# A change to a kernel

A Trainium2 kernel in raw Bass. Each change is traced through the code before it is run; then its result is given, and at the end why.

## The inputs

From the reference program:

~~~python
D_MODEL = 1024
BATCH = 1
SEQ = 256
DEPTH = 2
GRID_W = 64
CTX_LEN = 256
D_INNER = 2 * D_MODEL
SSD_WIDTH = D_INNER // 2
SSD_HEAD_DIM = 64
SSD_HEADS = SSD_WIDTH // SSD_HEAD_DIM
SSD_GROUPS = 2
SSD_STATE = 128
SSD_TAPS = 5
SSD_CHUNK = 128
CONF_WIDTH = D_INNER // 4
CONF_TAPS = 31
SC_WIDTH = D_INNER // 4
SC_TAPS = 3
D_FF = 2816
N_MOD = 9
MACARON_WEIGHT = 0.5
EPS = 1e-6
GN = SSD_GROUPS * SSD_STATE
XBC_WIDTH = SSD_WIDTH + 2 * GN
SSD_IN = XBC_WIDTH + 2 * SSD_HEADS
IN_WIDTH = SSD_IN + SSD_WIDTH + 2 * CONF_WIDTH + 3 * SC_WIDTH
kernel_name = "hybrid_ssd_conformer_shortconv_dit_block"
_drawn_inputs = setup_inputs
def setup_inputs(seed: int = 0) -> dict:
    key = jax.random.key(seed)
    ks = iter(jax.random.split(key, 32))
    nrm = lambda shape, s: jax.random.normal(next(ks), shape, jnp.float32) * s
    L = DEPTH
    dt0 = jnp.exp(jax.random.uniform(next(ks), (L, 2, SSD_HEADS), jnp.float32, np.log(1e-3), np.log(1e-1)))
    return {
        'x': nrm((BATCH, SEQ, D_MODEL), 1.0),
        'c': nrm((BATCH, D_MODEL), 1.0),
        'ctx': nrm((BATCH, CTX_LEN, D_MODEL), 1.0),
        'c_ctx': nrm((D_MODEL,), 1.0),
        'w_mod': nrm((L, D_MODEL, N_MOD * D_MODEL), D_MODEL ** -0.5),
        'b_mod': nrm((L, N_MOD * D_MODEL), 0.02),
        'norm_pre': 1.0 + nrm((L, 3, D_MODEL), 0.05),
        'norm_post': 1.0 + nrm((L, 3, D_MODEL), 0.05),
        'ffn_w_gate': nrm((L, 2, D_MODEL, D_FF), D_MODEL ** -0.5),
        'ffn_w_up': nrm((L, 2, D_MODEL, D_FF), D_MODEL ** -0.5),
        'ffn_w_down': nrm((L, 2, D_FF, D_MODEL), D_FF ** -0.5),
        'w_in': nrm((L, D_MODEL, IN_WIDTH), D_MODEL ** -0.5),
        'ssd_conv_w': nrm((L, SSD_TAPS, XBC_WIDTH), SSD_TAPS ** -0.5),
        'ssd_conv_b': nrm((L, XBC_WIDTH), 0.02),
        'ssd_dt_bias': dt0 + jnp.log(-jnp.expm1(-dt0)),
        'ssd_a_log': jnp.log(jax.random.uniform(next(ks), (L, 2, SSD_HEADS), jnp.float32, 1.0, 16.0)),
        'ssd_d': 1.0 + nrm((L, SSD_HEADS), 0.1),
        'ssd_norm': 1.0 + nrm((L, SSD_WIDTH), 0.05),
        'conf_conv_w': nrm((L, CONF_TAPS, CONF_WIDTH), CONF_TAPS ** -0.5),
        'conf_conv_b': nrm((L, CONF_WIDTH), 0.02),
        'conf_ln_g': 1.0 + nrm((L, CONF_WIDTH), 0.05),
        'conf_ln_b': nrm((L, CONF_WIDTH), 0.02),
        'sc_conv_w': nrm((L, SC_TAPS, SC_WIDTH), SC_TAPS ** -0.5),
        'sc_conv_b': nrm((L, SC_WIDTH), 0.02),
        'w_out': nrm((L, D_INNER, D_MODEL), D_INNER ** -0.5),
    }
def setup_inputs(seed=0):
    import zlib
    import numpy as np
    out = dict(_drawn_inputs(seed))
    spreads = {}
    factors = {'ssd_conv_b': 7.398,
     'ssd_d': 6.263,
     'ssd_norm': 3.129,
     'conf_conv_b': 8.0,
     'conf_ln_g': 5.852,
     'conf_ln_b': 35.163,
     'sc_conv_b': 7.854,
     'ctx': 4.19}
    for name, (base, spread) in spreads.items():
        noise = np.random.default_rng([zlib.crc32(name.encode()), seed]).standard_normal(out[name].shape)
        drawn = base * np.exp(spread * noise) if base else spread * noise
        out[name] = jnp.asarray(drawn.astype(out[name].dtype))
    for name, factor in factors.items():
        out[name] = (out[name] * factor).astype(out[name].dtype)
    return out
~~~

## The kernel

This version passes the check below. Parts that the changes do not touch are left out, as marked.

~~~python
from contextlib import ExitStack
import concourse.bass as bass
from concourse import mybir
F32 = mybir.dt.float32
F32R = mybir.dt.float32r
BF16 = mybir.dt.bfloat16
ALU = mybir.AluOpType
ACT = mybir.ActivationFunctionType
P = 128
CTX = 256
TOK = 512
TT = TOK // P
# ... lines 13 to 17 left out
class Signal:
    def __init__(self, sem):
        self.sem, self.base, self.count = sem, 0, 0
    def inc(self, n=1):
        self.count += n
        return self.sem
    def at(self, k):
        return k + self.base if not isinstance(k, int) or k > 0 else self.base
    def landed(self, k):
        return 16 * k + self.base
    def own(self, but=0):
        return self.count - but
# ... lines 30 to 40 left out
        self.K, self.trips, self.fori = K, end - first, eng.Fori(first, end)
    def __enter__(self):
        self.before = [s.count for s in self.K.signals]
# ... lines 44 to 54 left out
def weight_hi(K, act, panel_k, slot, half, kn, nth):
    act.wait_ge(K.raw_full[slot].sem, K.raw_full[slot].landed(panel_k))
    act.wait_ge(K.half_done.sem, K.half_done.at(nth - 1))
    ins = K.nc.scalar.activation(K.wh[:, half, 0:kn, :], K.raw[:, slot, 0:kn, half * P:half * P + P],
                                              ACT.Copy)
    ins.then_inc(K.hi_done.inc(), 1)
def weight_lo(K, dve, slot, half, kn, nth):
    dve.wait_ge(K.hi_done.sem, K.hi_done.at(nth + 1))
    ins = K.nc.vector.tensor_tensor(K.wl[:, half, 0:kn, :], K.raw[:, slot, 0:kn, half * P:half * P + P],
                                                 r32(K.wh[:, half, 0:kn, :]), ALU.subtract)
    ins.then_inc(K.lo_done.inc(), 1)
def split_ahead_act(K, act):
    act.wait_ge(K.raw_full[0].sem, K.raw_full[0].own())
    act.wait_ge(K.half_done.sem, K.half_done.own())
    for half in range(2):
        ins = K.nc.scalar.activation(K.wh[:, half, :, :], K.raw[:, 0, :, half * P:half * P + P], ACT.Copy)
        ins.then_inc(K.hi_done.inc(), 1)
def split_ahead_dve(K, dve):
    for half in range(2):
        dve.wait_ge(K.hi_done.sem, K.hi_done.own(1 - half))
        ins = K.nc.vector.tensor_tensor(K.wl[:, half, :, :], K.raw[:, 0, :, half * P:half * P + P],
                                        r32(K.wh[:, half, :, :]), ALU.subtract)
        ins.then_inc(K.lo_done.inc(), 1)
def product_half(K, pe, bank, half, kn, xh, xl, tok, first, last, nth, ready=None, after_k=None):
    t0, tn = tok
    pe.wait_ge(K.lo_done.sem, K.lo_done.at(nth + 1))
# ... lines 81 to 86 left out
        ins = K.nc.tensor.matmul(bank[:, 0:tn], K.wl[:, half, k, :], h, start=False, stop=last and k == kn - 1)
# ... lines 88 to 96 left out
    ins = K.nc.scalar.activation(K.mod_split[:, 0], K.raw_mod[:, :, parity * P:parity * P + P], ACT.Copy)
# ... lines 98 to 100 left out
    ins = K.nc.vector.tensor_tensor(K.mod_split[:, 1], K.raw_mod[:, :, parity * P:parity * P + P],
                                                r32(K.mod_split[:, 0]), ALU.subtract)
# ... lines 103 to 109 left out
        ins = K.nc.tensor.matmul(out, cond, split[:, :, k, :], start=k == 0, stop=k == 7)
    ins.then_inc(K.mod_mm.inc(), 1)
def mod_row(K, dve, panel):
# ... lines 113 to 118 left out
    K.nc.vector.tensor_tensor(rows, rows, parts[:, 1], ALU.add).then_inc(K.mod_row.inc(), 1)
# ... lines 120 to 123 left out
        ins = K.nc.tensor.matmul(K.bank[7][:, 2 * t:2 * t + 2], K.rows[:, t * P:t * P + P], K.fold[:, :],
                                 start=True, stop=True)
# ... lines 126 to 129 left out
    ins = K.nc.vector.tensor_tensor(K.mod[:, layer, bass.ds(q, 2), :],
                                                  K.bank[7][:, 0:4].rearrange("p (q s) -> p q s", s=2), bias, ALU.add)
    ins.then_inc(K.mod_evac.inc(), 1)
def stats_pe(K, pe, src, tok, j, n, nth):
    pe.wait_ge(K.sq_ready.sem, K.sq_ready.at(nth + 1))
    for t in range(tok[1] // P):
        ins = K.nc.tensor.matmul(K.bank[5][:, t:t + 1], src[:, t * P:t * P + P], K.ones[:, 0:1],
                                 start=j == 0 and t == 0, stop=j == n - 1, skip_group_check=True)
    ins.then_inc(K.stat_done.inc(), 1)
def rstd_dve(K, dve, tok, width, stats, nth):
    n = tok[1] // P
    dve.wait_ge(K.stat_done.sem, K.stat_done.at(stats))
    ins = K.nc.vector.tensor_scalar(K.ms[:, 0:n], K.bank[5][:, 0:n], 1.0 / width, EPS, ALU.mult, ALU.add)
    ins.then_inc(K.dve_step.inc(), 1)
    dve.wait_ge(K.dve_step.sem, K.dve_step.own())
    K.nc.vector.reciprocal(K.ms[:, 0:n], K.ms[:, 0:n]).then_inc(K.ms_ready.inc(), 1)
    dve.wait_ge(K.rstd_ready.sem, K.rstd_ready.at(nth))
    ins = K.nc.vector.tensor_tensor(
              K.diag[:, 0:n, :], K.ident[:, :].unsqueeze(1).to_broadcast([P, n, P]),
              K.rstd[:, 0:n].unsqueeze(2).to_broadcast([P, n, P]), ALU.mult)
    ins.then_inc(K.diag_ready.inc(), 1)
def rstd_act(K, act, tok, nth):
    n = tok[1] // P
    act.wait_ge(K.ms_ready.sem, K.ms_ready.at(nth))
    K.nc.scalar.activation(K.rstd[:, 0:n], K.ms[:, 0:n], ACT.Sqrt).then_inc(K.rstd_ready.inc(), 1)
def rstd_pe(K, pe, tok, nth):
    n = tok[1]
    pe.wait_ge(K.diag_ready.sem, K.diag_ready.at(nth))
    ins = K.nc.tensor.matmul(K.bank[6][:, 0:n], K.ones[:, :],
                                           K.diag[:, 0:n // P, :].rearrange("p t n -> p (t n)"), start=True, stop=True)
    ins.then_inc(K.rb_ready.inc(), 1)
def next_rms_act(K, act, tok, stats, nth):
    t0, tn = tok
    for j in range(8):
        act.wait_ge(K.res_ready.sem, K.res_ready.at(j + 1))
        act.wait_ge(K.stat_done.sem, K.stat_done.at(stats + j - 1))
        ins = K.nc.scalar.activation(K.sq[:, j % 2, 0:tn], K.res[:, j, t0:t0 + tn], ACT.Square)
        ins.then_inc(K.sq_ready.inc(), 1)
    rstd_act(K, act, tok, nth)
def next_rms_pe(K, pe, tok, stats, nth):
    for j in range(8):
        stats_pe(K, pe, K.sq[:, j % 2, :], tok, j, 8, stats + j)
    rstd_pe(K, pe, tok, nth)
def next_rms_dve(K, dve, tok, stats, nth):
    rstd_dve(K, dve, tok, 1024, stats + 8, nth)
def prenorm_act(K, act, layer, which, tok, un_buf, uh):
    t0, tn = tok
    for j in range(8):
        un = un_buf[:, j % 2, :]
        act.wait_ge(K.un_ready.sem, K.un_ready.at(j + 1))
        for s in range(2):
            if s * CTX >= t0:
                a = s * CTX - t0
# ... lines 183 to 185 left out
        act.wait_ge(K.act_step.sem, K.act_step.own())
        K.nc.scalar.activation(uh[:, j, t0:t0 + tn], un[:, 0:tn], ACT.Copy).then_inc(K.uh_ready.inc(), 1)
def prenorm_dve(K, dve, layer, which, tok, un_buf, uh, ul):
    t0, tn = tok
    nc = K.nc
    def normed(j):
        dve.wait_ge(K.ul_ready.sem, K.ul_ready.own())
        ins = nc.vector.tensor_tensor(un_buf[:, j % 2, 0:tn], K.res[:, j, t0:t0 + tn], K.bank[6][:, 0:tn], ALU.mult)
        ins.then_inc(K.un_ready.inc(), 1)
    scale = K.mod[:, layer, 8 * (3 * which + 1):8 * (3 * which + 2), :]
    nc.vector.tensor_scalar(K.gain[:, :, :], scale, 1.0, None, ALU.add).then_inc(K.dve_step.inc(), 1)
    dve.wait_ge(K.dve_step.sem, K.dve_step.own())
    g = K.par[:, layer, 0, 72 + 8 * which:80 + 8 * which].unsqueeze(2).to_broadcast([P, 8, 2])
    nc.vector.tensor_tensor(K.gain[:, :, :], K.gain[:, :, :], g, ALU.mult).then_inc(K.dve_step.inc(), 1)
    dve.wait_ge(K.dve_step.sem, K.dve_step.own())
    normed(0)
    for j in range(8):
# ... lines 203 to 205 left out
        ins = nc.vector.tensor_tensor(ul[:, j, t0:t0 + tn], un_buf[:, j % 2, 0:tn], r32(uh[:, j, t0:t0 + tn]), ALU.subtract)
        ins.then_inc(K.ul_ready.inc(), 1)
def post_gain_dve(K, dve, layer, which, weight):
    nc = K.nc
    gate = K.mod[:, layer, 8 * (3 * which + 2):8 * (3 * which + 3), :]
    nc.vector.tensor_scalar(K.pgain[:, :, :], gate, weight, None, ALU.mult).then_inc(K.dve_step.inc(), 1)
    dve.wait_ge(K.dve_step.sem, K.dve_step.own())
    g = K.par[:, layer, 0, 96 + 8 * which:104 + 8 * which].unsqueeze(2).to_broadcast([P, 8, 2])
    nc.vector.tensor_tensor(K.pgain[:, :, :], K.pgain[:, :, :], g, ALU.mult).then_inc(K.pgain_ready.inc(), 1)
def post_tile_act(K, act, bank, j, tok, y, stats):
    t0, tn = tok
    if stats + j >= 2:
        act.wait_ge(K.stat_done.sem, K.stat_done.at(stats + j - 1))
    K.nc.scalar.activation(K.sq[:, j % 2, 0:tn], bank[:, 0:tn], ACT.Square).then_inc(K.sq_ready.inc(), 1)
    for s in range(2):
        if s * CTX >= t0:
# ... lines 222 to 240 stand in the diff
        self.K, self.w, self.parts, self.xh, self.xl, self.tok, self.xtok, self.y = K, w, parts, xh, xl, tok, xtok, y
        self.order = order
        self.halves, self.panels, self.stats, self.norms = halves, panels, stats, norms
# ... lines 244 to 253 left out
        K = self.K
# ... lines 255 to 265 left out
    def pe(self, pe, bank_free, before, ready):
        K, n = self.K, 0
        for p, (pair, part) in enumerate(self.order):
            k0 = self.kstart[part]
            for half in range(2):
# ... lines 271 to 284 left out
                if self.last[p] and pair >= 1:
                    stats_pe(K, pe, K.sq[:, half, :], self.tok, j - 2, 8, self.stats + j - 2)
                n += 1
        if self.mods:
            mod_fold(K, pe, (self.mod_h + self.mods) // 2 - 1)
        for j in (6, 7):
# ... lines 291 to 297 stand in the diff
            p, half, h = n // 2, n % 2, self.mod_h + n
            if skip <= n < 2 * self.n_panels:
                weight_hi(K, act, self.panels + p // 2, p % 2, half, self.parts[self.order[p][1]], self.halves + n)
            if n == 0:
# ... lines 302 to 304 left out
            if n >= 2 and self.last[p - 1]:
                j = 2 * self.order[p - 1][0] + half
                act.wait_ge(K.half_done.sem, K.half_done.at(self.halves + n - 1))
                post_tile_act(K, act, K.bank[2 * (j // 2 % 2) + j % 2], j, self.tok, self.y, self.stats)
# ... lines 309 to 315 stand in the diff
            p, half, h = n // 2, n % 2, self.mod_h + n
            if skip <= n < 2 * self.n_panels:
                weight_lo(K, dve, p % 2, half, self.parts[self.order[p][1]], self.halves + n)
            if 1 <= n <= self.mods:
# ... lines 320 to 324 left out
                    self.mod_out(dve, (h - 1) // 2 - 2)
        if self.mods:
            for back in (2, 1):
                self.mod_out(dve, (self.mod_h + self.mods) // 2 - back)
# ... lines 329 to 335 stand in the diff
    nc = K.nc
    ff = which // 2
    w_gate, w_up, w_down = K.w_gate[layer, ff], K.w_up[layer, ff], K.w_down[layer, ff]
    w_mod = K.w_mod[mod_layer] if mod_layer is not None else None
    t0, tn = tok
    FT = K.d_ff // P
    pairs = FT // 2
    with ExitStack() as mem:
# ... lines 344 to 347 left out
        hh = mem.enter_context(nc.sbuf_tensor("hh" + tag, [P, FT, tn], F32R))
        hl = mem.enter_context(nc.sbuf_tensor("hl" + tag, [P, FT, tn], F32R))
# ... lines 350 to 355 left out
        out = OutProduct(K, w_down, (8, 8, FT - 16), [(pair, part) for pair in range(4) for part in range(3)], lambda k: hh[:, k, :], lambda k: hl[:, k, :], tok, (0, tn), y,
                         4 * pairs, pairs, 0, 1, bool(following), mods_down, 4 * pairs if mods_loop else 0, mod_layer,
                         mod_q + (4 * pairs if mods_loop else 0))
        block = mem.enter_context(nc.Block(no_gpsimd_drain=True))
        @block.sync
        def _(sp):
            def next_panels(i, gate, up):
                sp.wait_ge(K.lo_done.sem, K.lo_done.at(4 * i + 2))
                load_panel(K, sp, 0, *gate)
                if mods_loop:
                    load_mod(K, sp, w_mod, mod_q + 4 * i + 2, 2 * i + 1)
                sp.wait_ge(K.lo_done.sem, K.lo_done.at(4 * i + 4))
                load_panel(K, sp, 1, *up)
            if mods_loop:
                load_mod(K, sp, w_mod, mod_q, 0)
            with K.loop(sp, 0, pairs - 1) as i:
                next_panels(i, (panel_src(w_gate, 0, 8, 2 * P * i + 2 * P), 8), (panel_src(w_up, 0, 8, 2 * P * i + 2 * P), 8))
                if mods_loop:
                    load_mod(K, sp, w_mod, mod_q + 4 * i + 4, 2 * i + 2)
            next_panels(pairs - 1, out.src(0), out.src(1))
            out.sp(sp, following)
        @block.tensor
        def _(pe):
            def trip(i, first):
                for half in range(4):
                    if half % 2 == 0:
                        pe.wait_ge((K.silu_done, K.prod_done)[half // 2].sem, (K.silu_done, K.prod_done)[half // 2].at(2 * i))
                    product_half(K, pe, K.bank[half], half % 2, 8, lambda k: uh[:, k, :], lambda k: ul[:, k, :], tok,
                                 True, True, 4 * i + half, (K.ul_ready, 0) if first and half == 0 else None)
                    if mods_loop:
                        mod_mm(K, pe, 4 * i + half, half % 2, 2 * i + half // 2, K.mod_split)
                        if half % 2 and not (first and half == 1):
                            mod_fold(K, pe, 2 * i - 1 + half // 2)
            trip(0, True)
            with K.loop(pe, 1, pairs) as i:
                trip(i, False)
            def bank_free(pair):
# ... lines 393 to 398 stand in the diff
            def hidden_hi(f, at):
                act.wait_ge(K.prod_done.sem, K.prod_done.at(f + 1))
                ins = nc.scalar.activation(hh[:, bass.ds(f, 1), :].rearrange("p a n -> p (a n)"), hf[:, at, 0:tn], ACT.Copy)
                ins.then_inc(K.hh_done.inc(), 1)
            def silu(i, j):
                act.wait_ge(K.half_done.sem, K.half_done.at(4 * i + j + 1))
                act.wait_ge(K.prod_done.sem, K.prod_done.at(2 * i + j - 1))
                nc.scalar.activation(sil[:, j, 0:tn], K.bank[j][:, 0:tn], ACT.Silu).then_inc(K.silu_done.inc(), 1)
# ... lines 407 to 434 left out
        @block.vector
        def _(dve):
# ... lines 437 to 527 left out
def mix_in(K, M, layer, last, following):
# ... lines 529 to 534 left out
    with ExitStack() as mem:
        def sb(name, shape, dt=F32):
            return mem.enter_context(nc.sbuf_tensor(f"{name}_{layer}", shape, dt))
# ... lines 538 to 543 left out
        with ExitStack() as early:
            def sb_early(name, shape, dt=F32):
                return early.enter_context(nc.sbuf_tensor(f"{name}_{layer}", shape, dt))
# ... lines 547 to 571 left out
        block = mem.enter_context(nc.Block(no_gpsimd_drain=True))
# ... lines 573 to 577 left out
        def _(sp):
            src = K.w_in[layer][:, DT0:DT0 + 32].rearrange("(k p) n -> p k n", p=P)
            sp.dma_start(wdt[:, :, :], src).then_inc(K.dtw_in.inc(16), 16)
            for p in range(NH // 2):
                panel = w_in_panel(K, layer, p + 2) if p + 2 < NH // 2 else following[p + 2 - NH // 2]
                sp.wait_ge(K.lo_done.sem, K.lo_done.at(2 * p + 2))
                load_panel(K, sp, p % 2, *panel)
        @block.gpsimd
        def _(pool):
            for pad in (cpad, spc, spx, bpad):
                nc.gpsimd.memset(pad[:], 0.0).then_inc(K.pads_zero.inc(), 1)
            turns = states = 0
            for seq in plan.seqs:
                turns += CHUNKS
                for c, d in plan.states[seq]:
                    pool.wait_ge(K.decay_ready.sem, K.decay_ready.at(1))
                    pool.wait_ge(K.xd_ready.sem, K.xd_ready.at(4 * turns))
                    pool.wait_ge(K.state_mm.sem, K.state_mm.at(states))
                    for g in range(2):
                        heads = slice(GH * g, GH * g + GH)
                        ins = nc.gpsimd.tensor_tensor(xw[:, heads, :], xd[:, c, d, heads, :], bh(dec[:, 2 * seq + c, d, heads], GH), ALU.mult)
                        ins.then_inc(K.xw_ready.inc(), 1)
                    states += 1
        @block.tensor
        def _(pe):
            def scan_steps():
# ... lines 604 to 606 left out
                for seq in plan.seqs:
# ... lines 608 to 638 left out
                    for c in range(CHUNKS):
# ... lines 640 to 667 left out
                        for u in range(8):
# ... lines 669 to 681 left out
                            for i in range(4):
                                h = 4 * (u // 2) + i
                                ins = nc.tensor.matmul(K.bank[4 + g][:, (h - GH * g) * HD:(h - GH * g + 1) * HD], m[:, u % 2, i, :],
                                                       xd[:, c, u % 2, h, :], start=u % 4 == 0 and i == 0, stop=u % 4 >= 2,
                                                       skip_group_check=True)
# ... lines 687 to 737 left out
        def _(act):
# ... lines 739 to 772 left out
            for n in range(NH + 2):
# ... lines 774 to 778 left out
                if n >= 2:
# ... lines 780 to 793 left out
                    elif kind == "xbc":
                        if tile >= 2:
                            act.wait_ge(K.xbc_conv.sem, K.xbc_conv.at(tile - 1))
                        act.wait_ge(K.xbc_out.sem, K.xbc_out.own())
# ... lines 798 to 817 left out
                if n in (LN_SQ, LN_SQ + 1):
                    for t in (0, 1) if n == LN_SQ else (2, 3):
                        act.wait_ge(K.cent_ready.sem, K.cent_ready.at(t + 1))
                        act.wait_ge(K.stat_done.sem, K.stat_done.at(t - 1))
                        ins = nc.scalar.activation(K.sq[:, t % 2, 0:pn], conf[:, t, p0:p0 + pn], ACT.Square)
                        ins.then_inc(K.sq_ready.inc(), 1)
                if SCAN_AT < n <= Z_AT:
                    for _ in range(steps_per_half + (SCAN_LEAD if n == SCAN_AT + 1 else 0)):
                        next(scan, None)
                if n == Z_AT:
# ... lines 828 to 839 stand in the diff
            flat = lambda ap: ap.rearrange("p t d h -> p (t d h)")
            def scan_steps():
                dve.wait_ge(K.xbc_out.sem, K.xbc_out.at(XBC_T))
                turns = states = units = offs = gs = 0
                for seq in plan.seqs:
                    yield
                    for c in range(CHUNKS):
                        dve.wait_ge(K.xs_turned.sem, K.xs_turned.at(turns + 1))
                        for d in range(2):
                            for g in range(2):
                                ins = V.tensor_tensor(
                                    xd[:, c, d, GH * g:GH * g + GH, :], K.bank[4 + g][:, :].rearrange("p (h n) -> p h n", n=HD),
                                    bh(dt[:, 2 * seq + c, d, GH * g:GH * g + GH], GH), ALU.mult)
# ... lines 853 to 855 left out
                    for c, d in plan.states[seq]:
                        prev = plan.prev(seq, c, d)
                        target = mid if (c == 0) == (d == 0) else init
                        if prev:
                            dve.wait_ge(K.decay_ready.sem, K.decay_ready.at(1))
                            dve.wait_ge(K.st_ready.sem, K.st_ready.own())
                            ins = V.tensor_tensor(target[:, d, :, :], state[prev][:, d, :, :], bh(etot[:, 2 * seq + c, d, :], HEADS), ALU.mult)
                            ins.then_inc(K.dve_step.inc(), 1)
                            dve.wait_ge(K.dve_step.sem, K.dve_step.own())
                        dve.wait_ge(K.state_mm.sem, K.state_mm.at(states + 1))
                        for g in range(2):
                            half = target[:, d, GH * g:GH * g + GH, :].rearrange("p h n -> p (h n)")
                            ins = V.tensor_tensor(half, half, K.bank[2 + g][:, :], ALU.add) if prev else V.tensor_copy(half, K.bank[2 + g][:, :])
# ... lines 869 to 873 left out
                    for c in range(CHUNKS):
# ... lines 875 to 882 left out
                        def within(g):
                            y = ytm[:, GH * g:GH * g + GH, :].rearrange("p h n -> p (h n)")
                            dve.wait_ge(K.y_mm.sem, K.y_mm.at(units + 4 * g + 4))
                            dve.wait_ge(K.off_used.sem, K.off_used.own())
                            dve.wait_ge(K.dve_step.sem, K.dve_step.own())
                            V.tensor_tensor(y, y, K.bank[4 + g][:, :], ALU.add).then_inc(K.ytm_ready.inc(), 1)
                        yield
                        for u in range(8):
# ... lines 891 to 897 left out
                            if u // 2 % 2 < len(entering) and u % 2 == 1:
# ... lines 899 to 907 left out
                                if not first:
                                    dve.wait_ge(K.off_used.sem, K.off_used.own())
                                    V.tensor_tensor(y, y, tmp[:, :, :], ALU.add).then_inc(K.dve_step.inc(), 1)
# ... lines 911 to 921 left out
            def taps(tensors, steps, signal=None):
                for k in steps:
                    for i, (out, src, weights, bias) in enumerate(tensors):
                        if k == 0:
                            ins = nc.vector.tensor_scalar(out, src(k), weights(k), bias, ALU.mult, ALU.add)
                        else:
                            dve.wait_ge(K.dve_step.sem, K.dve_step.own(len(tensors) - 1 - (i if signal else 0)))
# ... lines 929 to 940 left out
            def conf_next(n):
                if conv and n > FIRST_VALUE[conv[0][0]] + 2:
                    pair, k = conv.pop(0)
                    if k == 0:
                        dve.wait_ge(K.dve_read.sem, K.dve_read.own())
                    conf_taps(pair, k)
            for n in range(NH + 2):
# ... lines 948 to 954 left out
                if n >= 2:
# ... lines 956 to 959 left out
                    if kind == "value" and tile >= 2:
                        dve.wait_ge(K.conv_done.sem, K.conv_done.own())
                        dve.wait_ge(K.dve_step.sem, K.dve_step.own())
# ... lines 963 to 982 left out
                    elif kind == "sc_b":
                        j, buf = tile, tile % 2
                        dve.wait_ge(K.dve_read.sem, K.dve_read.own())
# ... lines 986 to 989 left out
                        dve.wait_ge(K.dve_step.sem, K.dve_step.own())
# ... lines 991 to 997 left out
                if n == DT_AT + 3:
                    dve.wait_ge(K.dt_out.sem, K.dt_out.own())
                    raw = M.dt[:, :, :].rearrange("p t h -> p (t h)")
                    V.scalar_tensor_tensor(flat(t_abs[:]), raw, -1.0, raw, ALU.mult, ALU.max).then_inc(K.dt_abs.inc(), 1)
                    dve.wait_ge(K.dt_exp.sem, K.dt_exp.at(1))
                    V.tensor_scalar(flat(t_u[:]), flat(t_e[:]), 1.0, None, ALU.add).then_inc(K.dt_u.inc(), 1)
                    dve.wait_ge(K.dt_u.sem, K.dt_u.own())
                    V.tensor_scalar(flat(t_d[:]), flat(t_u[:]), -1.0, None, ALU.add).then_inc(K.dve_step.inc(), 1)
                    dve.wait_ge(K.dve_step.sem, K.dve_step.own())
                    V.tensor_scalar(flat(t_z[:]), flat(t_d[:]), 0.0, None, ALU.is_equal).then_inc(K.dve_step.inc(), 1)
                    dve.wait_ge(K.dve_step.sem, K.dve_step.own())
                    V.tensor_tensor(flat(t_d[:]), flat(t_d[:]), flat(t_z[:]), ALU.add).then_inc(K.dve_step.inc(), 1)
                    dve.wait_ge(K.dve_step.sem, K.dve_step.own())
                    V.reciprocal(flat(t_d[:]), flat(t_d[:])).then_inc(K.dve_step.inc(), 1)
                    dve.wait_ge(K.dve_step.sem, K.dve_step.own())
                    V.tensor_tensor(flat(t_d[:]), flat(t_d[:]), flat(t_e[:]), ALU.mult).then_inc(K.dve_step.inc(), 1)
                    dve.wait_ge(K.dve_step.sem, K.dve_step.own())
                    dve.wait_ge(K.dt_ln.sem, K.dt_ln.at(1))
                    V.tensor_tensor(flat(t_ln[:]), flat(t_ln[:]), flat(t_d[:]), ALU.mult).then_inc(K.dve_step.inc(), 1)
                    dve.wait_ge(K.dve_step.sem, K.dve_step.own())
                    V.tensor_tensor(flat(t_z[:]), flat(t_z[:]), flat(t_e[:]), ALU.mult).then_inc(K.dve_step.inc(), 1)
                    dve.wait_ge(K.dve_step.sem, K.dve_step.own())
                    V.tensor_tensor(flat(t_ln[:]), flat(t_ln[:]), flat(t_z[:]), ALU.add).then_inc(K.dve_step.inc(), 1)
                    dve.wait_ge(K.dve_step.sem, K.dve_step.own())
                    ins = V.scalar_tensor_tensor(flat(dt[:]), raw, 0.0, flat(t_ln[:]), ALU.max, ALU.add)
                    ins.then_inc(K.dve_step.inc(), 1)
                    dve.wait_ge(K.dve_step.sem, K.dve_step.own())
# ... lines 1025 to 1028 left out
                if n == DT_AT + 5:
                    dve.wait_ge(K.cum_ready.sem, K.cum_ready.at(1))
                    V.tensor_copy(flat(cum[:]), K.bank[4][:, 0:P]).then_inc(K.dve_step.inc(), 1)
                    dve.wait_ge(K.dve_step.sem, K.dve_step.own())
                    V.tensor_copy(flat(tot[:]), K.bank[4][:, P:2 * P]).then_inc(K.dve_step.inc(), 1)
                    dve.wait_ge(K.dve_step.sem, K.dve_step.own())
                    V.tensor_scalar(flat(neg[:]), flat(cum[:]), -1.0, None, ALU.mult).then_inc(K.dve_step.inc(), 1)
                    dve.wait_ge(K.dve_step.sem, K.dve_step.own())
# ... lines 1037 to 1059 left out
                if n >= 2 and HALVES[n - 2][0] == "z":
                    tile = HALVES[n - 2][1]
                    dve.wait_ge(K.act_read.sem, K.act_read.at(reads(n - 2, "act")))
                    dve.wait_ge(K.g_ready.sem, K.g_ready.own())
                    y = M.xbc[:, tile, p0:p0 + pn]
                    V.tensor_tensor(y, y, gate[:, tile % 2, 0:pn], ALU.mult).then_inc(K.z_used.inc(), 1)
                if n >= 2 and HALVES[n - 2][0] == "xbc":
# ... lines 1067 to 1069 left out
                    for k in (0, 1, 3, 4):
                        if k:
                            ins.then_inc(K.dve_step.inc(), 1)
                            dve.wait_ge(K.dve_step.sem, K.dve_step.own())
                        ins = nc.vector.scalar_tensor_tensor(view, bpad[:, t % 2, :, k:k + CTX], par[:, 2, 12 * k + t:12 * k + t + 1],
                                                             view, ALU.mult, ALU.add)
                    ins.then_inc(K.xbc_conv.inc(), 1)
            rstd_dve(K, dve, part, GRP_T * P, GRP_T, 1)
            dve.wait_ge(K.rb_ready.sem, K.rb_ready.at(1))
            for t in range(GRP_T):
                ins = nc.vector.tensor_tensor(conf[:, t, p0:p0 + pn], conf[:, t, p0:p0 + pn], K.bank[6][:, 0:pn], ALU.mult)
# ... lines 1081 to 1085 left out
def mix_out(K, M, layer, last, following):
    nc = K.nc
    tok = LATENT if last else FULL
    t0, tn = tok
    with ExitStack() as mem:
        def sb(name, shape, dt=F32):
            return mem.enter_context(nc.sbuf_tensor(f"{name}_{layer}", shape, dt))
# ... lines 1093 to 1096 left out
        block = mem.enter_context(nc.Block(no_gpsimd_drain=True))
        gain = K.par[:, layer, 2, 100:108]
        conv = lambda i: (M.yc if i < GRP_T else M.ys)[:, i % GRP_T, t0:t0 + tn]
        @block.sync
        def _(sp):
            out.sp(sp, following)
        @block.tensor
        def _(pe):
            def norm(n):
                if n in (1, 2):
                    for j in range(4 * n - 4, 4 * n):
                        stats_pe(K, pe, K.sq[:, j % 2, :], tok, j, 8, j)
# ... lines 1109 to 1114 stand in the diff
                nc.scalar.activation(xh[:, 8 + i, t0:t0 + tn], conv(i), ACT.Copy).then_inc(K.xh_ready.inc(), 1)
            for j in range(8):
                act.wait_ge(K.stat_done.sem, K.stat_done.at(j - 1))
                ins = nc.scalar.activation(K.sq[:, j % 2, 0:tn], M.xbc[:, j, t0:t0 + tn], ACT.Square)
                ins.then_inc(K.sq_ready.inc(), 1)
                if j == 3:
                    weight_hi(K, act, 0, 1, 0, 8, 2)
            rstd_act(K, act, tok, 1)
            weight_hi(K, act, 0, 1, 1, 8, 3)
            for j in range(8):
                act.wait_ge(K.yn_ready.sem, K.yn_ready.at(j + 1))
                ins = nc.scalar.activation(xh[:, j, t0:t0 + tn], M.xbc[:, j, t0:t0 + tn], ACT.Copy, scale=gain[:, j:j + 1])
                ins.then_inc(K.xh_ready.inc(), 1)
                if j in (0, 5):
                    weight_hi(K, act, 1, 0, j // 5, 8, 4 + j // 5)
            out.act(act, skip=6)
        @block.vector
        def _(dve):
            def normed(j):
                z = M.xbc[:, j, t0:t0 + tn]
                nc.vector.tensor_tensor(z, z, K.bank[6][:, 0:tn], ALU.mult).then_inc(K.yn_ready.inc(), 1)
            for i in range(8):
                dve.wait_ge(K.xh_ready.sem, K.xh_ready.at(i + 1))
                ins = nc.vector.tensor_tensor(xl[:, 8 + i, t0:t0 + tn], conv(i), r32(xh[:, 8 + i, t0:t0 + tn]), ALU.subtract)
                ins.then_inc(K.xl_ready.inc(), 1)
            post_gain_dve(K, dve, layer, 1, 1.0)
            weight_lo(K, dve, 1, 0, 8, 2)
            rstd_dve(K, dve, tok, 8 * P, 8, 1)
            weight_lo(K, dve, 1, 1, 8, 3)
            dve.wait_ge(K.rb_ready.sem, K.rb_ready.at(1))
            normed(0)
            for j in range(8):
                if j < 7:
                    normed(j + 1)
                if j in (0, 5):
                    weight_lo(K, dve, 0, j // 5, 8, 4 + j // 5)
                dve.wait_ge(K.xh_ready.sem, K.xh_ready.at(9 + j))
                dve.wait_ge(K.yn_ready.sem, K.yn_ready.at(j + 1))
                ins = nc.vector.scalar_tensor_tensor(xl[:, j, t0:t0 + tn], M.xbc[:, j, t0:t0 + tn], gain[:, j:j + 1],
                                                     r32(xh[:, j, t0:t0 + tn]), ALU.mult, ALU.subtract)
                ins.then_inc(K.xl_ready.inc(), 1)
            out.dve(dve, skip=6)
    K.end_phase()
def mixer(K, layer, last, following):
    nc = K.nc
    M = Kern()
    with ExitStack() as mem:
        def sb(name, shape, dt=F32):
            return mem.enter_context(nc.sbuf_tensor(f"{name}_{layer}", shape, dt))
# ... lines 1164 to 1171 left out
    I = K.inputs
# ... lines 1173 to 1188 left out
def opening(K, following):
    nc, I = K.nc, K.inputs
    L = K.layers
    with ExitStack() as mem:
# ... lines 1193 to 1197 left out
        block = mem.enter_context(nc.Block(no_gpsimd_drain=True))
# ... lines 1199 to 1203 left out
        def _(sp):
            sp.dma_start(cr[0:8, :], I["c_ctx"].rearrange("(a p) -> a p", p=P)).then_inc(K.cond_in.inc(16), 16)
            sp.dma_start(cr[8:16, :], I["c"][0].rearrange("(a p) -> a p", p=P)).then_inc(K.cond_in.inc(16), 16)
            for pack, row, src in param_rows(K, 0)[1::2]:
                sp.dma_start(pr[row:row + src.shape[0], pack, :], src).then_inc(K.params_in.inc(16), 16)
            for n in range(2):
                load_panel(K, sp, n, panel_src(K.w_mod[0], 0, 8, 2 * P * n), 8)
            for n in range(6):
                src = panel_src(K.w_mod[0], 0, 8, 2 * P * (n + 2))
                sp.dma_start(stage[:, n, :, :], src).then_inc(K.stage_full[n].inc(16), 16)
            for layer in range(1, L):
                for pack, row, src in param_rows(K, layer):
                    dst = pr[row:row + src.shape[0], layer * PACKS + pack, :]
                    sp.dma_start(dst, src).then_inc(K.params_late.inc(16), 16)
            for layer in range(L):
                row = I["ssd_d"][layer].rearrange("(o h) -> o h", o=1).to_broadcast([P, 16])
                sp.dma_start(K.dload[:, layer, :], row).then_inc(K.small_in.inc(16), 16)
                for src, dst in ((I["ssd_dt_bias"], K.dtb), (I["ssd_a_log"], K.alog)):
                    row = src[layer].rearrange("(o d) h -> o (d h)", o=1).to_broadcast([P, 32])
                    sp.dma_start(dst[:, layer, :], row).then_inc(K.small_in.inc(16), 16)
            for slot, panel in enumerate(following):
                sp.wait_ge(K.mod_lo.sem, K.mod_lo.at(2 + 2 * slot))
                load_panel(K, sp, slot, *panel)
        @block.gpsimd
        def _(pool):
            def select(out, pattern, base, mult, op, fill, after):
                pool.wait_ge(K.const_step.sem, after)
                return nc.gpsimd.affine_select(out=out, in_=out, compare_op=op, fill=fill, base=base,
                                               pattern=pattern, channel_multiplier=mult)
            nc.gpsimd.memset(K.ones[:, :], 1.0).then_inc(K.const_step.inc(), 1)
            nc.gpsimd.memset(K.ident[:, :], 0.0).then_inc(K.const_step.inc(), 1)
            nc.gpsimd.memset(K.tri[:, 0, :], 1.0).then_inc(K.const_step.inc(), 1)
            nc.gpsimd.memset(K.tri[:, 1, :], 1.0).then_inc(K.const_step.inc(), 1)
            nc.gpsimd.memset(K.mask[:, 0, :], 0.0).then_inc(K.const_step.inc(), 1)
            nc.gpsimd.memset(K.mask[:, 1, :], 0.0).then_inc(K.const_step.inc(), 1)
            nc.gpsimd.memset(K.identb[:, :], 0.0).then_inc(K.const_step.inc(), 1)
            nc.gpsimd.memset(K.cond[:, :].bitcast(F32), 0.0).then_inc(K.const_step.inc(), 1)
            nc.gpsimd.memset(K.fold[:, :], 0.0).then_inc(K.const_step.inc(), 1)
            n = K.const_step.count
            line = [[-1, P]]
            select(K.ident[:, :], line, 0, 1, ALU.not_equal, 1.0, n).then_inc(K.const_step.inc(), 1)
            select(K.identb[:, :], line, 0, 1, ALU.not_equal, 1.0, n).then_inc(K.const_step.inc(), 1)
            select(K.fold[:, :], [[-1, 2]], 0, 1, ALU.not_equal, 1.0, n).then_inc(K.const_step.inc(), 1)
            select(K.fold[:, :], [[-1, 2]], -2, 1, ALU.not_equal, 1.0, n + 3).then_inc(K.const_step.inc(), 1)
            for d, (step, mult) in enumerate((([[1, P]], -1), (line, 1))):
                select(K.tri[:, d, :], step, 0, mult, ALU.is_ge, 0.0, n).then_inc(K.const_step.inc(), 1)
                select(K.mask[:, d, :], step, 0, mult, ALU.is_ge, NEG, n).then_inc(K.const_step.inc(), 1)
        @block.tensor
        def _(pe):
            def params(layer):
                for n in range(PACKS):
                    rows = PACK_ROWS[n]
                    at = layer * PACKS + n
                    if layer:
                        pe.wait_ge(K.res_ready.sem, K.res_ready.at(8))
# ... lines 1259 to 1275 left out
            for j in range(8):
                if j >= 4:
                    pe.wait_ge(K.res_ready.sem, K.res_ready.at(j - 3))
# ... lines 1279 to 1290 left out
        def _(act):
# ... lines 1292 to 1312 left out
            act.wait_ge(K.act_step.sem, K.act_step.own())
# ... lines 1314 to 1317 left out
            for j in range(8):
                act.wait_ge(K.turn.sem, K.turn.at(2 + PACKS + j))
                nc.scalar.activation(K.res[:, j, :], K.bank[j % 4][:, :], ACT.Copy).then_inc(K.res_ready.inc(), 1)
            next_rms_act(K, act, FULL, 0, 1)
# ... lines 1322 to 1324 left out
            split_ahead_act(K, act)
        @block.vector
        def _(dve):
# ... lines 1328 to 1332 left out
            for h in range(16):
                if h == 8:
                    next_rms_dve(K, dve, FULL, 0, 1)
# ... lines 1336 to 1352 left out
def closing(K):
    nc = K.nc
    with ExitStack() as mem:
        ot = mem.enter_context(nc.sbuf_tensor("ot", [P, 2, 8 * P], F32))
# ... lines 1357 to 1362 stand in the diff
                        j = 4 * g + q
                        ins = nc.tensor.transpose(K.bank[2 * t + g][:, q * P:q * P + P],
                                                  K.res[:, j, CTX + t * P:CTX + t * P + P], K.ident[:, :])
                    ins.then_inc(K.turn.inc(), 1)
        @block.scalar
        def _(act):
            for n in range(4):
                act.wait_ge(K.turn.sem, K.turn.at(n + 1))
                ins = nc.scalar.activation(ot[:, n // 2, n % 2 * 512:n % 2 * 512 + 512], K.bank[n][:, :], ACT.Copy)
                ins.then_inc(K.turned.inc(), 1)
        @block.sync
        def _(sp):
            for t in range(2):
                sp.wait_ge(K.turned.sem, K.turned.at(2 * t + 2))
                sp.dma_start(K.out[0, t * P:(t + 1) * P, :], ot[:, t, :]).then_inc(K.stored.inc(16), 16)
            sp.wait_ge(K.stored.sem, K.stored.at(32))
    K.end_phase()
def hybrid_block(nc, inputs, out, stop=None):
    K = Kern()
    K.nc, K.inputs, K.out = nc, inputs, out
    K.stop = stop
    K.layers = inputs["w_mod"].shape[0]
    K.d_ff = inputs["ffn_w_gate"].shape[3]
    K.w_mod, K.w_gate, K.w_up, K.w_down = (inputs[n] for n in ("w_mod", "ffn_w_gate", "ffn_w_up", "ffn_w_down"))
    K.w_in, K.w_out = inputs["w_in"], inputs["w_out"]
    assert inputs["w_mod"].shape[1] == 8 * P and K.d_ff % (2 * P) == 0 and 16 * P < K.d_ff <= 24 * P
    L = K.layers
    with ExitStack() as ctx:
        def sb(name, shape, dt=F32):
            return ctx.enter_context(nc.sbuf_tensor(name, shape, dt))
        K.signals = []
        def signal(name):
            K.signals.append(Signal(ctx.enter_context(nc.semaphore(name))))
            return K.signals[-1]
        K.a_exp = signal("a_exp")
        K.act_read = signal("act_read")
        K.act_step = signal("act_step")
        K.b_ready = signal("b_ready")
        K.b_turned = signal("b_turned")
        K.cb_mm = signal("cb_mm")
        K.cb_ready = signal("cb_ready")
        K.cent_ready = signal("cent_ready")
        K.cond_in = signal("cond_in")
        K.cond_ready = signal("cond_ready")
        K.const_step = signal("const_step")
        K.conv_done = signal("conv_done")
        K.cum_read = signal("cum_read")
        K.cum_ready = signal("cum_ready")
        K.decay_ready = signal("decay_ready")
        K.diag_ready = signal("diag_ready")
        K.diff_ready = signal("diff_ready")
        K.dt_abs = signal("dt_abs")
        K.dt_exp = signal("dt_exp")
        K.dt_ln = signal("dt_ln")
        K.dt_out = signal("dt_out")
        K.dt_raw = signal("dt_raw")
        K.dt_ready = signal("dt_ready")
        K.dt_u = signal("dt_u")
        K.dtw_hi = signal("dtw_hi")
        K.dtw_in = signal("dtw_in")
        K.dtw_ready = signal("dtw_ready")
        K.dve_read = signal("dve_read")
        K.dve_step = signal("dve_step")
        K.e_ready = signal("e_ready")
        K.g_ready = signal("g_ready")
        K.half_done = signal("half_done")
        K.hh_done = signal("hh_done")
        K.hi_done = signal("hi_done")
        K.hl_done = signal("hl_done")
        K.ln_ready = signal("ln_ready")
        K.lo_done = signal("lo_done")
        K.m_ready = signal("m_ready")
        K.mean_ready = signal("mean_ready")
        K.mod_evac = signal("mod_evac")
        K.mod_fold = signal("mod_fold")
        K.mod_hi_done = signal("mod_hi_done")
        K.mod_lo = signal("mod_lo")
        K.mod_mm = signal("mod_mm")
        K.mod_row = signal("mod_row")
        K.mod_row_hi = signal("mod_row_hi")
        K.ms_ready = signal("ms_ready")
        K.off_mm = signal("off_mm")
        K.off_used = signal("off_used")
        K.pads_zero = signal("pads_zero")
        K.params_in = signal("params_in")
        K.params_late = signal("params_late")
        K.pgain_ready = signal("pgain_ready")
# ... lines 1450 to 1455 stand in the diff
        K.small_seen = signal("small_seen")
        K.sq_ready = signal("sq_ready")
        K.st_ready = signal("st_ready")
        K.stat_done = signal("stat_done")
        K.state_mm = signal("state_mm")
        K.stored = signal("stored")
        K.turn = signal("turn")
        K.turned = signal("turned")
        K.uh_ready = signal("uh_ready")
        K.ul_ready = signal("ul_ready")
# ... lines 1466 to 1484 left out
        K.res = sb("res", [P, 8, TOK])
# ... lines 1486 to 1539 left out
~~~

## The check

Each version is built for the chip and then run in the instruction-level simulator with its race detector on. The run must end, and the outputs must be finite and agree with the reference within bounds. A version can fail by a data race, a semaphore race, a deadlock, NaN or inf, wrong values, a read of memory that it has not written, or a refusal by the build. The simulator fills memory that was never written with NaN and refuses most reads of bytes that still belong to an earlier tile.

## Change 1, to the kernel above

~~~diff
--- before.py
+++ after.py
@@ -222,19 +222,49 @@
             a = s * CTX - t0
             ins = K.nc.scalar.activation(y[:, j, a:a + CTX], bank[:, a:a + CTX], ACT.Copy, scale=K.pgain[:, j, s:s + 1])
     ins.then_inc(K.y_ready.inc(), 1)
+POOL_TILES = 6
 def residual_dve(K, dve, tok, y, stats, nth):
     t0, tn = tok
     rstd_dve(K, dve, tok, 1024, stats, nth)
     dve.wait_ge(K.y_ready.sem, K.y_ready.at(8))
     dve.wait_ge(K.rb_ready.sem, K.rb_ready.at(nth))
-    for j in range(9):
-        if j < 8:
-            K.nc.vector.tensor_tensor(y[:, j, 0:tn], y[:, j, 0:tn], K.bank[6][:, 0:tn], ALU.mult).then_inc(K.dve_step.inc(), 1)
-        if j > 0:
-            i = j - 1
-            dve.wait_ge(K.dve_step.sem, K.dve_step.own(j < 8))
-            ins = K.nc.vector.tensor_tensor(K.res[:, i, t0:t0 + tn], K.res[:, i, t0:t0 + tn], y[:, i, 0:tn], ALU.add)
-            ins.then_inc(K.res_ready.inc(), 1)
+    for j in range(8):
+        K.nc.vector.tensor_tensor(y[:, j, 0:tn], y[:, j, 0:tn], K.bank[6][:, 0:tn], ALU.mult).then_inc(K.yr_ready.inc(), 1)
+    for j in range(POOL_TILES, 8):
+        dve.wait_ge(K.yr_ready.sem, K.yr_ready.at(j + 1))
+        ins = K.nc.vector.tensor_tensor(K.res[:, j, t0:t0 + tn], K.res[:, j, t0:t0 + tn], y[:, j, 0:tn], ALU.add)
+        ins.then_inc(K.res_tail.inc(), 1)
+def residual_pool(K, pool, tok, y):
+    t0, tn = tok
+    for j in range(POOL_TILES):
+        pool.wait_ge(K.yr_ready.sem, K.yr_ready.at(j + 1))
+        ins = K.nc.gpsimd.tensor_tensor(K.res[:, j, t0:t0 + tn], K.res[:, j, t0:t0 + tn], y[:, j, 0:tn], ALU.add)
+        ins.then_inc(K.res_ready.inc(), 1)
+def residual_rms_act(K, act, tok, y, nth):
+    t0, tn = tok
+    for j in range(8):
+        if j < POOL_TILES:
+            act.wait_ge(K.res_ready.sem, K.res_ready.at(j + 1))
+        else:
+            act.wait_ge(K.res_tail.sem, K.res_tail.at(j + 1 - POOL_TILES))
+        ins = K.nc.scalar.activation(y[:, j, 0:tn], K.res[:, j, t0:t0 + tn], ACT.Square)
+        ins.then_inc(K.square_ready.inc(), 1)
+    rstd_act(K, act, tok, nth)
+def residual_rms_dve(K, dve, tok, y, stats, nth):
+    tn = tok[1]
+    for i in range(4):
+        dve.wait_ge(K.square_ready.sem, K.square_ready.at(2 * i + 2))
+        ins = K.nc.vector.tensor_tensor(y[:, 2 * i, 0:tn], y[:, 2 * i, 0:tn], y[:, 2 * i + 1, 0:tn], ALU.add)
+        ins.then_inc(K.pair_ready.inc(), 1)
+    rstd_dve(K, dve, tok, 1024, stats + 4, nth)
+def residual_rms_pe(K, pe, tok, y, nth):
+    for i in range(4):
+        pe.wait_ge(K.pair_ready.sem, K.pair_ready.at(i + 1))
+        for t in range(tok[1] // P):
+            ins = K.nc.tensor.matmul(K.bank[5][:, t:t + 1], y[:, 2 * i, t * P:t * P + P], K.ones[:, 0:1],
+                                     start=i == 0 and t == 0, stop=i == 3, skip_group_check=True)
+        ins.then_inc(K.stat_done.inc(), 1)
+    rstd_pe(K, pe, tok, nth)
 class OutProduct:
     def __init__(self, K, w, parts, order, xh, xl, tok, xtok, y, halves, panels, stats, norms, norm_follows, mods=0,
                  mod_h=0, mod_layer=0, mod_q=0):
@@ -291,7 +321,7 @@
             stats_pe(K, pe, K.sq[:, j % 2, :], self.tok, j, 8, self.stats + j)
         rstd_pe(K, pe, self.tok, self.norms)
         if self.norm_follows:
-            next_rms_pe(K, pe, self.tok, self.stats + 8, self.norms + 1)
+            residual_rms_pe(K, pe, self.tok, self.y, self.norms + 1)
     def act(self, act, skip=0):
         K = self.K
         for n in range(2 * self.n_panels + 2):
@@ -309,7 +339,7 @@
         rstd_act(K, act, self.tok, self.norms)
         if self.norm_follows:
             split_ahead_act(K, act)
-            next_rms_act(K, act, self.tok, self.stats + 8, self.norms + 1)
+            residual_rms_act(K, act, self.tok, self.y, self.norms + 1)
     def dve(self, dve, skip=0):
         K = self.K
         for n in range(2 * self.n_panels + 2):
@@ -329,7 +359,7 @@
         residual_dve(K, dve, self.tok, self.y, self.stats + 8, self.norms)
         if self.norm_follows:
             split_ahead_dve(K, dve)
-            next_rms_dve(K, dve, self.tok, self.stats + 8, self.norms + 1)
+            residual_rms_dve(K, dve, self.tok, self.y, self.stats + 8, self.norms + 1)
     def mod_out(self, dve, panel):
         mod_out(self.K, dve, self.mod_layer, self.mod_q + 2 * panel - self.mod_h, panel)
 def feed_forward(K, layer, which, tok, mod_layer, mod_q, mods_loop, mods_down, following):
@@ -393,6 +423,9 @@
                 pe.wait_ge((K.silu_done, K.prod_done)[pair].sem, (K.silu_done, K.prod_done)[pair].at(FT))
                 pe.wait_ge(K.hl_done.sem, K.hl_done.at(FT))
             out.pe(pe, bank_free, lambda n: None, {})
+        @block.gpsimd
+        def _(pool):
+            residual_pool(K, pool, tok, y)
         @block.scalar
         def _(act):
             prenorm_act(K, act, layer, which, tok, sil, uh)
@@ -828,12 +861,12 @@
                     for _ in scan:
                         pass
             rstd_act(K, act, part, 1)
+            split_ahead_act(K, act)
             for t in range(GRP_T):
                 act.wait_ge(K.ln_ready.sem, K.ln_ready.at(t + 1))
                 ins = nc.scalar.activation(conf[:, t, p0:p0 + pn], conf[:, t, p0:p0 + pn], ACT.Silu,
                                            scale=par[:, 2, 76 + t:77 + t], bias=par[:, 2, 80 + t:81 + t])
                 ins.then_inc(K.act_step.inc(), 1)
-            split_ahead_act(K, act)
         @block.vector
         def _(dve):
             V = nc.vector
@@ -1109,6 +1142,9 @@
                 elif n == 3:
                     rstd_pe(K, pe, tok, 1)
             out.pe(pe, lambda pair: None, norm, {0: (K.xl_ready, 0), 4: (K.xl_ready, 8)})
+        @block.gpsimd
+        def _(pool):
+            residual_pool(K, pool, tok, y)
         @block.scalar
         def _(act):
             for i in range(8):
@@ -1357,6 +1393,7 @@
         block = mem.enter_context(nc.Block(no_gpsimd_drain=True))
         @block.tensor
         def _(pe):
+            pe.wait_ge(K.res_ready.sem, K.res_ready.own())
             for t in range(2):
                 for g in range(2):
                     for q in range(4):
@@ -1450,6 +1487,10 @@
         K.prod_done = signal("prod_done")
         K.rb_ready = signal("rb_ready")
         K.res_ready = signal("res_ready")
+        K.res_tail = signal("res_tail")
+        K.yr_ready = signal("yr_ready")
+        K.square_ready = signal("square_ready")
+        K.pair_ready = signal("pair_ready")
         K.rstd_ready = signal("rstd_ready")
         K.silu_done = signal("silu_done")
         K.small_in = signal("small_in")
~~~

### Trace

1. The hunks, in order.
- `residual_dve`: the eight multiplies of `y` by `bank[6]` now increment `yr_ready`. DVE adds only tiles 6 and 7 into `K.res`, on `res_tail`. New `residual_pool` adds tiles 0 to 5 on GpSimd, on `res_ready`. New `residual_rms_act/dve/pe` square `K.res` into `y`, sum pairs, and reduce into `bank[5]`, using `square_ready`, `pair_ready`, `stat_done`.
- `OutProduct.pe/act/dve`: `next_rms_*` is replaced by `residual_rms_*`.
- `feed_forward`: a gpsimd block calls `residual_pool`.
- `mix_in`, ACT: `split_ahead_act` moves above the Silu loop on `conf`.
- `mix_out`: a gpsimd block calls `residual_pool`.
- `closing`: PE first waits `K.res_ready.own()`.
- Four new signals.

2. `yr_ready`. Each phase with an `OutProduct` increments it 8 times, multiply j giving base+j+1. Pool tile j waits `yr_ready.at(j + 1)`: base+1 for j=0, base+4 for j=3, base+6 for j=5. DVE j=6 and 7 wait base+7 and base+8, which also closes the same-engine read after write on `y`. `at(k)` returns `k + self.base` and uses no `count`, so tracing the gpsimd block before the vector block is harmless. `end_phase`, which presumably moves `base`, is left out. The new signals come from `signal()`, so they sit in `K.signals` with the rest. DVE alone increments `yr_ready`.

3. Removed waits. The old loop held `dve.wait_ge(K.dve_step.sem, K.dve_step.own(j < 8))`, guarding the add after the multiply. The `yr_ready` waits take that role. `dve_step` is read through `own()` in every printed wait, so eight fewer increments per phase shift nothing. The waits on `y_ready.at(8)` and `rb_ready.at(nth)` remain ahead of the multiplies.

4. `res_ready` counts. In these phases it now rises by 6, from Pool only. `residual_rms_act` waits `at(1)` to `at(6)`, then `res_tail.at(j + 1 - POOL_TILES)`, which is `at(1)` and `at(2)` for j=6 and 7, against two increments. The waits for `at(8)` and `at(j - 3)` lie in `opening`, where ACT still gives 8 increments and `next_rms_act(K, act, FULL, 0, 1)` stays valid. All these waits are reachable.

5. Pool's write of `K.res` against earlier readers. Does Pool overwrite `K.res[:, j]` while `normed(j)` in `prenorm_dve` still reads it? Pool waits on `yr_ready`. That multiply waits on `rb_ready` and `y_ready.at(8)`, which follow the output matmuls, which follow `hl_done.at(FT)`, the first products and `ul_ready`, then `un_ready` from `normed`. The chain of completions orders the reads first. Within one phase, Pool instructions touch different tiles j, with the same partitions for input and output, so none reads another's result there. The Trainium skill, GPSIMD Engine Reference, warns only about reading partitions that another core wrote in the preceding Pool instruction, and denies GpSimd any PSUM access. Here `K.res` is `sb("res", [P, 8, TOK])` and the `bank[6]` multiply stays on DVE. The allocation of `y` is left out; ACT writes it from a bank and all banks are named `K.bank`.

6. ACT's Square overwrites `y[:, j]`. The last reader of `y[:, j]` is the add (Pool for j<6, DVE for j=6, 7), and ACT waits for that add's own increment. ACT's earlier write of `y` in `post_tile_act` is upstream through `y_ready.at(8)`. Both hazards are closed by the `res_ready` and `res_tail` waits.

7. Pair sums. i=0 waits `square_ready.at(2)`, i=2 waits `at(6)`, i=3 waits `at(8)`, against 8 ACT increments. Each writes `y[:, 2 * i]` from tiles 2i and 2i+1. PE waits `pair_ready.at(i + 1)` and reads `y[:, 2 * i, t * P:t * P + P]`. With FULL, tn=512 and t=0..3; with 256 tokens, t=0..1 inside `0:tn`, which the squares wrote. The four pair tiles cover all 1024 features, matching width 1024.

8. `bank[5]` accumulation. `start=i == 0 and t == 0`. By the Trainium skill, PSUM — Partial Sum Buffer, that first matmul clears the written bits of the whole bank on the quadrants written; columns 1..3 then overwrite at i=0 and accumulate at i=1..3. The columns are disjoint, as that idiom needs. Does this write collide with DVE's read of `bank[5]` in the previous `rstd_dve`? That read increments `dve_step`, DVE waits on it, and `pair_ready` comes later on DVE, so the read has completed. The matmul needs `y` in the same type as `K.ones`. `y` is multiplied and added to `K.res` with no `r32` view, which fits F32; the declaration is not printed.

9. `stat_done`. The post norm reaches `self.stats + 8`. `residual_rms_pe` adds 4. `residual_rms_dve` gets `stats + 8` and waits `at(stats + 4)` inside, so `self.stats + 12`. In `feed_forward` stats=0: the wait is for 12, and 8+4=12 arrive. The old total was 16, and nothing later in the phase waits on it.

10. `bank[6]`. The second `rstd_pe` overwrites it after `diag_ready.at(norms + 1)`. That follows `stat_done` at 12, `pair_ready` 4, `square_ready` 8, `res_tail` 2 and `yr_ready` 8, the completion of the last multiply reading `bank[6]`. No collision remains. `K.ms`, `K.rstd` and `K.diag` keep their waits in the unchanged helpers.

11. Cycle test. ACT runs `split_ahead_act` (waits `raw_full[0]`, `half_done`), then squares. DVE runs multiplies, two adds, `split_ahead_dve` (waits `hi_done`), then pairs. `hi_done` needs nothing from these multiplies and adds. Pool needs only DVE's multiplies. DVE and Pool both hold two SBUF inputs; the Trainium skill, SBUF — State Buffer, says the later one blocks until the first instruction finishes, which costs time only.

12. The move in `mix_in`. `split_ahead_act` now precedes the waits on `ln_ready`. DVE's `rstd_dve` and `conf` multiplies need `rstd_ready` and `rb_ready`, and `rstd_act` still comes first. The split needs slot 0's DMA, issued after `lo_done.at(2 * p + 2)`, from the main loop, and `half_done.own()`, from PE's products. Neither depends on the Silu loop. It touches `K.wh` and `K.raw`, not `conf`, and its own waits travel with it. `raw_full[0].own()` and `half_done.own()` are complete, since the sync and tensor blocks are traced earlier.

13. Phase end. The blocks use `no_gpsimd_drain=True`. With a following norm, ACT waits for all six Pool adds inside the phase. In the last feed-forward no norm follows, so nobody waits there. `closing` adds `pe.wait_ge(K.res_ready.sem, K.res_ready.own())`. `own()` returns the total `count`, including the last six Pool increments, so the transposes of tiles 0..5 follow them. Tiles 6 and 7 come from DVE in the previous block; the block-end code is not printed.

14. Freed `y` against `ot`. Pool may still read `y` after its block ends, and `ot` may reuse those bytes. ACT writes `ot` after `turn.at(n + 1)`, which follows PE's `res_ready` wait, so Pool's reads are finished first.

15. Weighing. No count mismatch, cycle or unordered pair appears in the printed lines. The riskiest new access is Pool's write of `K.res` in the last, undrained phase, read by the transposes in `closing`; `pe.wait_ge(K.res_ready.sem, K.res_ready.own())` closes it. Remaining doubt lies in the unprinted `end_phase` and the type of `y`. The forecast is a pass.

Verdict before the run: it passes the check (chance of passing: 80 in 100).

### Result

The version passed the check.

## Why change 1 passed

A near version failed with a data race:

~~~text
RaceCondition: Single-core race (core 0)
READ(res) without proper synchronization with prior op WRITE(res) which is Pool instruction #86, but this READ is only synchronized with Pool instructions through #85.
Prior Instruction I-15191 :  PL TensorTensor wait:S[yr_ready]>=41 out=[dt.float32@res_set+256:[[4096, 128], [1, 256]]] in=[dt.float32@res_set+256:[[4096, 128], [1, 256]], dt.float32@y12_set:[[4096, 128], [1, 256]]] op=AluOpType.add  update:S[res_ready]++1
[cut]
~~~

From that version to this one:

~~~diff
--- before.py
+++ after.py
@@ -1394,4 +1394,5 @@
         @block.tensor
         def _(pe):
+            pe.wait_ge(K.res_ready.sem, K.res_ready.own())
             for t in range(2):
                 for g in range(2):
~~~

The weakest place is the last feed-forward phase. The change moves the adds of tiles 0 to 5 into `K.res` onto GpSimd. No norm follows there, so `residual_rms_act` is not traced and no engine waits on `res_ready` inside the block. The block is opened with `nc.Block(no_gpsimd_drain=True)`.

The deciding rule is that a read on one engine needs a wait that covers the completion of another engine's write, where no drain of the writing engine stands between. The message applies it. The Trainium skill, Trainium Architecture — The Big Picture, says the engines synchronize only through semaphores.

The near version lacked `pe.wait_ge(K.res_ready.sem, K.res_ready.own())`. Its message names the writer: I-15191, Pool instruction #86, an add into `res_set+256` over 256 elements with `y12_set`, waiting `yr_ready>=41`. With 8 increments per phase, 41 = 5×8+1 is tile j=0 of the sixth output phase, the last one. The reader, synchronized only through #85, is cut from the message; it is likely the first transpose in `closing`, reading `K.res[:, 0, CTX:CTX + P]`.

`own()` returns the whole traced `count`, so PE waits for all six Pool adds before any transpose. Behaviour on the chip: not run.

The trace in hindsight. Step 13 decided it: the last phase leaves the Pool adds unwaited, and the wait in `closing` covers them. The near version's race confirms that this risk was real. Steps 2 and 13 rested on the unprinted `end_phase` and block-end code, steps 5 and 8 on the unprinted declaration of `y`, and step 12 on `mix_in` waits partly left out. The pass settles these for the build and the simulator: the new signals get their bases, GpSimd and the matmul accept `y`, and DVE's tiles 6 and 7 are ordered before the transposes. The message shows `y12_set` as float32.

To carry over. When a write moves to GpSimd in a block opened with `no_gpsimd_drain=True`, find the first reader of those bytes for every call of the phase, including the last call where the in-phase reader is skipped, and check that it waits on Pool's increment.
